# A change to a kernel

A Trainium2 kernel in Tile. Each change is traced through the code before it is run; then its result is given, and at the end why.

## The inputs

From the reference program:

~~~python
D_MODEL = 1024
BATCH = 1
SEQ = 512
DEPTH = 1
DEC_BATCH = 8
DEC_SEQ = 1
PAST_LEN = 4096
PAGE_SIZE = 128
RW_HEAD = 64
RW_HEADS = D_MODEL // RW_HEAD
D_RW = RW_HEADS * RW_HEAD
R_DECAY = 64
R_AAA = 64
R_GATE = 128
GN_EPS = 64e-5
D_LRU = D_MODEL
LRU_BLOCKS = 16
LRU_BS = D_LRU // LRU_BLOCKS
CONV_W = 4
LRU_C = 8.0
N_MEM = 256
XA_HEADS = 4
XA_HEAD = D_MODEL // XA_HEADS
D_FF = 4 * D_MODEL
ALPHA = (2 * DEPTH) ** 0.25
BETA = (8 * DEPTH) ** -0.25
LN_EPS = 1e-5
C_R = 0
C_K = C_R + D_RW
C_V = C_K + D_RW
C_W = C_V + D_RW
C_A = C_W + R_DECAY
C_G = C_A + R_AAA
N_SHIFT = C_G + R_GATE
C_U = N_SHIFT
C_Y = C_U + D_LRU
C_GATE = C_Y + D_LRU
N_IN = C_GATE + 2 * D_MODEL
kernel_name = 'rwkv7_rglru_gated_hybrid_step'
~~~

The reference program's inputs, by name, type and shape:

~~~text
x_prompt: float32 [1, 512, 1024]
x_sample: float32 [8, 1, 1024]
mem_prompt: float32 [1, 256, 1024]
cache_mem_k: float32 [1, 8, 256, 4, 256]
cache_mem_v: float32 [1, 8, 256, 4, 256]
state_rwkv: float32 [1, 8, 16, 64, 64]
state_rwkv_shift: float32 [1, 8, 3328]
state_lru_h: float32 [1, 8, 1024]
state_lru_conv: float32 [1, 8, 3, 1024]
w_in: float32 [1, 1024, 7424]
mu_shift: float32 [1, 3328]
rw_w0: float32 [1, 1024]
rw_w2: float32 [1, 64, 1024]
rw_a0: float32 [1, 1024]
rw_a2: float32 [1, 64, 1024]
rw_g2: float32 [1, 128, 1024]
rw_k_k: float32 [1, 16, 64]
rw_k_a: float32 [1, 16, 64]
rw_r_k: float32 [1, 16, 64]
rw_lnx_g: float32 [1, 16, 64]
rw_lnx_b: float32 [1, 16, 64]
rw_proj: float32 [1, 1024, 1024]
lru_conv_w: float32 [1, 4, 1024]
lru_conv_b: float32 [1, 1024]
lru_wa: float32 [1, 16, 64, 64]
lru_ba: float32 [1, 1024]
lru_wx: float32 [1, 16, 64, 64]
lru_bx: float32 [1, 1024]
lru_lambda: float32 [1, 1024]
lru_proj: float32 [1, 1024, 1024]
mix_gate_b: float32 [1, 2, 1024]
w_out_mix: float32 [1, 1024, 1024]
ln1_g: float32 [1, 1024]
ln1_b: float32 [1, 1024]
xa_wq: float32 [1, 1024, 1024]
xa_wk: float32 [1, 1024, 1024]
xa_wv: float32 [1, 1024, 1024]
xa_wo: float32 [1, 1024, 1024]
ln2_g: float32 [1, 1024]
ln2_b: float32 [1, 1024]
mlp_up: float32 [1, 1024, 4096]
mlp_down: float32 [1, 4096, 1024]
ln3_g: float32 [1, 1024]
ln3_b: float32 [1, 1024]
~~~

## The kernel

This version passes the check below. Parts that the changes do not touch are left out, as marked.

~~~python
from contextlib import ExitStack, contextmanager
import math
import concourse.bass as bass
import concourse.tile as tile
from concourse import mybir
from concourse.masks import make_identity
F32 = mybir.dt.float32
F32R = mybir.dt.float32r
AF = mybir.ActivationFunctionType
OP = mybir.AluOpType
AX = mybir.AxisListType
PSUM = bass.MemoryType.PSUM
# ... lines 13 to 15 left out
S = 512
NB = 8
T = S + NB
# ... lines 19 to 31 left out
def build(tc, d, dbg=None):
    nc = tc.nc
    ACT, DVE, POOL, SP = nc.scalar, nc.vector, nc.gpsimd, nc.sync
# ... lines 35 to 51 left out
    ps_mm = root.enter_context(tc.tile_pool(name="ps_mm", bufs=2, space=PSUM))
# ... lines 53 to 55 left out
    wraw = root.enter_context(tc.tile_pool(name="wraw", bufs=2))
    wsp = root.enter_context(tc.tile_pool(name="wsp", bufs=3))
    def mmps():
        return ps_mm.tile([128, 2, 512], F32, tag="mm", name="mm")
# ... lines 60 to 72 left out
            raw = raws[-1].tile([128, *shape], F32, tag="wr", name="wr")
            SP.dma_start(out=raw, in_=src)
        h = pool.tile([128, *shape], F32R, tag="wh", name="wh")
# ... lines 76 to 79 left out
        DVE.tensor_tensor(l, raw, h.bitcast(F32), op=OP.subtract)
# ... lines 81 to 100 left out
        (wh, wl), (xh, xl) = w, x
# ... lines 102 to 189 left out
    LR = root.enter_context(tc.tile_pool(name="LR", bufs=1))
# ... lines 191 to 219 left out
    for g in range(ng):
        if g % 4 == 0:
            sg = LR.tile([128, T], F32, tag="ti" if g else "tr", name="sg")
# ... lines 223 to 314 left out
    def late_params():
# ... lines 316 to 321 left out
        sp = LR.tile([128, T], F32, tag="a0", name="sp")
        t = [sp[:, 8 * i:8 * i + 8] for i in range(6)]
        DVE.tensor_scalar(t[0], lam, -1.0, None, op0=OP.mult)
        DVE.tensor_tensor(t[1], t[0], lam, op=OP.min)
        DVE.tensor_scalar(t[0], t[0], 0.0, None, op0=OP.max)
        ACT.activation(t[2], t[1], AF.Exp)
        DVE.tensor_scalar(t[3], t[2], 2.0, None, op0=OP.add)
        DVE.reciprocal(t[4], t[3])
        DVE.tensor_tensor(t[2], t[2], t[4], op=OP.mult)
        DVE.tensor_tensor(t[3], t[2], t[2], op=OP.mult)
# ... lines 332 to 335 left out
        DVE.tensor_tensor(t[4], t[4], t[2], op=OP.mult)
        DVE.scalar_tensor_tensor(t[5], t[4], 2.0, t[0], op0=OP.mult, op1=OP.add)
        DVE.tensor_scalar(c4, t[5], -4.0, None, op0=OP.mult)
        DVE.tensor_scalar(c4h, t[5], 2.0, None, op0=OP.mult)
# ... lines 340 to 384 left out
        DVE.tensor_tensor(out, prev, cur, op=OP.subtract)
        DVE.tensor_tensor(out, out, mu, op=OP.mult)
        DVE.tensor_tensor(out, out, cur, op=OP.add)
    def et(tag, bufs=None, pool=None):
        if pool is LR:
            return LR.tile([128, T], F32, tag=tag, name=tag)[:, 0:S]
# ... lines 391 to 394 left out
    def u_code(ti):
        cd = cd2 if ti == 25 else LR.tile([128, T], F32, tag="ya", name="cd1")
# ... lines 397 to 430 left out
    def u_L(i):
        def run_y(w):
            p = mm_full(w, X)
            ya, yb = et("ya", pool=LR), et("yb", pool=LR)
# ... lines 435 to 442 left out
        def run_u(w):
# ... lines 444 to 450 left out
            xt_ = LR.tile([128, T], F32, tag="xc", name="xc")
            xc = xt_[:, 0:S]
            ACT.copy(v2(ut[:, 3:S + 3]), p[:, :, 0:HA])
            ACT.activation(v2(xc), p[:, :, 0:HA], AF.Identity, scale=par("conv_w", 24 + i),
# ... lines 455 to 459 left out
            for jj in range(3):
                cw = par("conv_w", 8 * jj + i)
                DVE.scalar_tensor_tensor(xc, ut[:, jj:jj + S], cw, xc, op0=OP.mult, op1=OP.add)
                DVE.scalar_tensor_tensor(xt_[:, S:T], CB[:, :, jj, i], cw, xt_[:, S:T], op0=OP.mult, op1=OP.add)
            POOL.tensor_copy(SX[:, i, :], xt_[:, S:T])
            def gates():
                tr, ti = et("tr", pool=LR), et("ti", pool=LR)
# ... lines 467 to 473 left out
                DVE.scalar_tensor_tensor(xc, ti, 1.0, xc, op0=OP.add, op1=OP.mult)
                a0 = et("a0", pool=LR)
                ACT.activation(a0, tr, AF.Exp, scale=c4[:, i:i + 1], bias=c4[:, i:i + 1])
                ACT.activation(tr, tr, AF.Tanh, scale=c4h[:, i:i + 1], bias=c4h[:, i:i + 1])
                yield
                DVE.scalar_tensor_tensor(tr, a0, 1.0, tr, op0=OP.add, op1=OP.mult)
                DVE.tensor_scalar(a0, tr, -1.0, 1.0, op0=OP.mult, op1=OP.add)
                DVE.scalar_tensor_tensor(tr, a0, 1.0, tr, op0=OP.add, op1=OP.mult)
# ... lines 482 to 484 left out
                DVE.scalar_tensor_tensor(xc, xc, 0.5, tr, op0=OP.mult, op1=OP.mult)
                DVE.tensor_tensor_scan(ti, a0, xc, 0.0, op0=OP.mult, op1=OP.add)
# ... lines 487 to 550 left out
        DVE.tensor_tensor(kp, kp, k, op=OP.mult)
        yield
        DVE.tensor_tensor(bk[:, :, 1, :], ch(kp), ch(s1), op=OP.mult)
        DVE.scalar_tensor_tensor(kk, sq, 256.0, kk, op0=OP.mult, op1=OP.mult)
        yield
        DVE.tensor_tensor(ic, kk, ic, op=OP.mult)
# ... lines 557 to 611 left out
        DVE.tensor_tensor(bv, p, v, op=OP.mult)
# ... lines 613 to 632 left out
        DVE.transpose(out=T1.rearrange("p h c -> p c h"), in_=Tm[0:32].rearrange("p i c -> p c i"))
# ... lines 634 to 724 left out
    def stage_GN(J, hl=None):
        Q = [pair[2 * J], pair[2 * J + 1]]
        sqs = []
        for s, q in enumerate(Q):
# ... lines 729 to 733 left out
            sqs.append(et("a0", pool=LR) if s else et("v0") if J == 3 else
# ... lines 735 to 754 left out
            else:
                ACT.copy(hl[0][:, j, 0:S], y)
                DVE.tensor_tensor(hl[1][:, j, 0:S], y, hl[0][:, j, 0:S].bitcast(F32), op=OP.subtract)
            yield
    def bc(ap, n=NB):
        return ap.unsqueeze(2).to_broadcast([128, ap.shape[1], n])
    def slot(t, i, n=1):
        return t[:, 64 * i:64 * (i + n)].rearrange("p (j b) -> p j b", b=NB)
    def sample_lru():
        z = LR.tile([128, T], F32, tag="xc", name="sl")
        yb, t1, t2, t3 = (slot(z, i) for i in range(4))
        tc.keep_in_program_order(ACT.activation(t1, SY, AF.Square, scale=GC))
        DVE.scalar_tensor_tensor(t1, t1, 1.0, SY, op0=OP.add, op1=OP.mult)
        tc.keep_in_program_order(ACT.activation(t1, t1, AF.Tanh, scale=GS))
        DVE.scalar_tensor_tensor(yb, t1, 1.0, SY, op0=OP.add, op1=OP.mult)
        DVE.scalar_tensor_tensor(t1, SR, 1.0, bc(c4), op0=OP.add, op1=OP.mult)
        tc.keep_in_program_order(ACT.activation(t2, t1, AF.Exp))
        tc.keep_in_program_order(ACT.activation(t1, t1, AF.Tanh, scale=-0.5))
        DVE.scalar_tensor_tensor(t1, t2, 1.0, t1, op0=OP.add, op1=OP.mult)
        DVE.tensor_scalar(t2, t1, -1.0, 1.0, op0=OP.mult, op1=OP.add)
        DVE.scalar_tensor_tensor(t1, t2, 1.0, t1, op0=OP.add, op1=OP.mult)
        tc.keep_in_program_order(ACT.activation(t1, t1, AF.Ln, bias=tiny))
        tc.keep_in_program_order(ACT.activation(t1, t1, AF.Exp, scale=0.5))
        DVE.scalar_tensor_tensor(t3, SI, 1.0, SX, op0=OP.add, op1=OP.mult)
        DVE.scalar_tensor_tensor(t3, t3, 0.5, t1, op0=OP.mult, op1=OP.mult)
        h0 = par("h0", 0, 64).rearrange("p (b t) -> p t b", b=NB)
        DVE.tensor_tensor(t2, t2, h0, op=OP.mult)
        DVE.tensor_tensor(t2, t2, t3, op=OP.add)
        DVE.scalar_tensor_tensor(lin_s, yb, 0.5, t2, op0=OP.mult, op1=OP.mult)
        DVE.tensor_copy(HOUT[:, 1:9, :].rearrange("p b t -> p t b"), t2)
        POOL.tensor_copy(COUT[:, 1:9, 0:2, :], CB[:, :, 1:3, :])
        POOL.tensor_copy(COUT[:, 1:9, 2, :].rearrange("p b t -> p t b"), SU)
    sv_d = dram.tile([6, 64, 128], F32, name="sv_d")
    ysm_d = dram.tile([128, 64], F32, name="ysm_d")
    sr = {}
    def sample_vectors():
        m0, m1 = mst
        x3 = m0[:, 0:192].rearrange("p (j b) -> p j b", b=NB)
        t4, kk0, sq, icl, kp = (slot(m0, i) for i in range(3, 8))
        VS = m1[:, 0:384].rearrange("p (q b j) -> p q b j", q=6, b=NB)
        bvs = slot(m1, 6)
        sample_shift(x3, 0, 24)
        rs, ks_, vs = x3[:, 0:8], x3[:, 8:16], x3[:, 16:24]
        def vsv(q):
            return VS[:, q].rearrange("p b j -> p j b")
        DVE.tensor_scalar(t4, SLW[:, 0], 1.0, None, op0=OP.add)
        ACT.activation(vsv(1), t4, AF.Exp, scale=KAPPA)
        DVE.tensor_scalar(icl, SLW[:, 1], 0.5, 0.5, op0=OP.mult, op1=OP.add)
        DVE.tensor_tensor(kk0, ks_, bc(par("rw_k_k", 0, 8)), op=OP.mult)
        DVE.tensor_tensor(sq, kk0, kk0, op=OP.mult)
        yield
        p = ps1()
        PE.matmul(p[:, 0:64], bd1, sq.rearrange("p j b -> p (j b)"), start=True, stop=True)
        DVE.tensor_scalar(sq, p[:, 0:64].rearrange("p (j b) -> p j b", b=NB), 1e-24, None, op0=OP.max)
        ACT.activation(sq, sq, AF.Ln, scale=65536.0)
        ACT.activation(sq, sq, AF.Exp, scale=-0.5)
        DVE.scalar_tensor_tensor(kk0, sq, 256.0, kk0, op0=OP.mult, op1=OP.mult)
        DVE.tensor_scalar(vsv(0), kk0, -1.0, None, op0=OP.mult)
        DVE.tensor_tensor(vsv(2), kk0, icl, op=OP.mult)
        DVE.tensor_tensor(icl, icl, bc(par("rw_k_a", 0, 8)), op=OP.mult)
        DVE.tensor_tensor(icl, icl, bc(oka), op=OP.add)
        DVE.tensor_tensor(kp, icl, ks_, op=OP.mult)
        DVE.tensor_copy(vsv(3), kp)
        DVE.tensor_copy(vsv(4), vs)
        DVE.tensor_copy(vsv(5), rs)
        DVE.tensor_tensor(kp, kp, rs, op=OP.mult)
        DVE.tensor_tensor(kp, kp, bc(par("rw_r_k", 0, 8)), op=OP.mult)
        yield
        p = ps1()
        PE.matmul(p[:, 0:64], bd1, kp.rearrange("p j b -> p (j b)"), start=True, stop=True)
        DVE.tensor_tensor(bvs, p[:, 0:64].rearrange("p (j b) -> p j b", b=NB), vs, op=OP.mult)
        for g, n in ((0, 4), (4, 2)):
            p = ps1()
            for q in range(n):
                PE.transpose(p[0:64, q * 128:(q + 1) * 128], VS[:, g + q].rearrange("p b j -> p (b j)"), ident)
            VT = ut_[g // 4][0:64, 0:n * 128]
            ACT.copy(VT, p[0:64, 0:n * 128])
            SP.dma_start(out=sv_d[g:g + n].rearrange("q r n -> r q n"), in_=VT.rearrange("p (q n) -> p q n", q=n))
        SV = LR.tile([128, T], F32, tag="xc", name="SV")[:, 0:384].rearrange("p (q n) -> p q n", q=6)
        SP.dma_start(out=SV, in_=sv_d.rearrange("q r (h n) -> (r h) q n", h=2))
# ... lines 835 to 841 stand in the diff
    def sample_step(i):
        SV, sa, sb = sr["SV"], sr["sa"], sr["sb"]
        n = slice(8 * i, 8 * i + 8)
        def rows(t):
            return t[:, 0:512].rearrange("p (v k) -> p v k", k=64)
        St = rows(LR.tile([128, T], F32, tag=("tr", "ti", "a0")[i % 3], name="st"))
        if i % 3 == 0:
            P1, kv_ = (rows(E.tile([128, 512], F32, tag=f"v{a}", name="sp")) for a in range(2))
        else:
            P = Cp.tile([128, 2, 512], F32, tag="Am" if i % 3 == 1 else "Tm", name="sp")
            P1, kv_ = rows(P[:, 0]), rows(P[:, 1])
        POOL.dma_start(out=St, in_=d["state_rwkv"][0, :, :, n, :].rearrange("b h v k -> (b h) v k"))
        def kax(q):
            return SV[:, q:q + 1, :].to_broadcast([128, 8, 64])
        def vax(ap):
            return ap.unsqueeze(2).to_broadcast([128, 8, 64])
        POOL.tensor_tensor(kv_, kax(3), vax(SV[:, 4, n]), op=OP.mult)
        POOL.tensor_tensor(P1, St, kax(0), op=OP.mult)
        POOL.tensor_tensor(St, St, kax(1), op=OP.mult)
        def rest():
            Sn = rows(E.tile([128, 512], F32, tag="ic", name="sn", bufs=2))
            DVE.tensor_reduce(sa[:, n], P1, axis=AX.X, op=OP.add)
            DVE.tensor_tensor(P1, St, kax(5), op=OP.mult)
            DVE.tensor_tensor(Sn, kax(2), vax(sa[:, n]), op=OP.mult)
            DVE.tensor_reduce(sb[:, n], P1, axis=AX.X, op=OP.add)
            (POOL if i in (1, 7) else DVE).tensor_tensor(St, St, kv_, op=OP.add)
            DVE.tensor_tensor(Sn, Sn, St, op=OP.add)
            def store():
                SP.dma_start(out=d["s_rw"][0, :, :, n, :].rearrange("b h v k -> (b h) v k"), in_=Sn)
            return store
        return rest
    steps, stores = [], []
    def sample_steps(c):
        if stores:
            stores.pop(0)()
        if 1 < c:
            stores.append(steps.pop(0)())
        if c < 8:
            steps.append(sample_step(c))
    def sample_rows():
        sa, sb, dots = sr["sa"], sr["sb"], sr["dots"]
        DVE.scalar_tensor_tensor(sb, sa, dots[:, 0:1], sb, op0=OP.mult, op1=OP.add)
        DVE.scalar_tensor_tensor(sb, sr["SV"][:, 4], dots[:, 1:2], sb, op0=OP.mult, op1=OP.add)
        SP.dma_start(out=ysm_d, in_=sb)
        yv = ysm_d.rearrange("(b h) v -> b (h v)", b=NB)
        sr["ytk"] = []
        for g in range(2):
            ytk = LR.tile([128, T], F32, tag="tr" if g else "ti", name="ytk")[0:NB, 0:512]
            POOL.dma_start(out=ytk, in_=yv[:, 512 * g:512 * g + 512])
            sr["ytk"].append(ytk)
    def sample_feat():
        p = ps1()
        for g, ytk in enumerate(sr["ytk"]):
            for j in range(4):
                PE.transpose(p[:, (4 * g + j) * NB:(4 * g + j + 1) * NB], ytk[:, j * 128:(j + 1) * 128],
                             ident[0:NB, 0:NB])
        sq, kp = sr["sq"], sr["kp"]
        ACT.copy(sq.rearrange("p j b -> p (j b)"), p[:, 0:64])
    def sample_norm(hl):
        sq, kp = sr["sq"], sr["kp"]
        p = ps1()
        PE.matmul(p[:, 0:64], bd64, sq.rearrange("p j b -> p (j b)"), start=True, stop=True)
        DVE.tensor_tensor(sq, sq, p[:, 0:64].rearrange("p (j b) -> p j b", b=NB), op=OP.subtract)
        ACT.activation(kp, sq, AF.Square)
        p = ps1()
        PE.matmul(p[:, 0:64], bd64, kp.rearrange("p j b -> p (j b)"), start=True, stop=True)
        ACT.activation(kp, p[:, 0:64].rearrange("p (j b) -> p j b", b=NB), AF.Ln, bias=eps_gn)
        ACT.activation(kp, kp, AF.Exp, scale=-0.5)
        DVE.tensor_tensor(sq, sq, kp, op=OP.mult)
        DVE.tensor_tensor(sq, sq, bc(par("rw_lnx_g", 0, 8)), op=OP.mult)
        DVE.tensor_tensor(sq, sq, bc(par("rw_lnx_b", 0, 8)), op=OP.add)
        DVE.tensor_tensor(sq, sq, sr["bvs"], op=OP.add)
        DVE.tensor_tensor(sq, sq, SLW[:, 2], op=OP.mult)
        ACT.copy(hl[0][:, :, S:T], sq)
        DVE.tensor_tensor(hl[1][:, :, S:T], sq, hl[0][:, :, S:T].bitcast(F32), op=OP.subtract)
    def state_outs():
        rows_ = (("p_shift", 26, d["p_shift"].rearrange("o b (t p) -> (o b t) p", p=128)),
                 ("s_shift", 208, d["s_shift"].rearrange("o b (t p) -> (o b t) p", p=128)),
                 ("p_h", 8, d["p_h"].rearrange("o b (t p) -> (o b t) p", p=128)),
                 ("s_h", 64, d["s_h"].rearrange("o b (t p) -> (o b t) p", p=128)),
                 ("p_conv", 24, d["p_conv"].rearrange("o b j (t p) -> (o b j t) p", p=128)),
                 ("s_conv", 192, d["s_conv"].rearrange("o b j (t p) -> (o b j t) p", p=128)))
        ot = []
        for g in range(5):
            n = min(128, 522 - g * 128)
            if g % 4 == 0:
                p = ps1()
                t = LR.tile([128, T], F32, tag="tr" if g else "ti", name="ot")
# ... lines 930 to 943 left out
    pin_ = tc.keep_in_program_order
    def lin_load(k):
        t = LR.tile([128, T], F32, tag=("tr", "ti", "a0", "ya", "yb")[k % 5], name="rw")[:, 0:S]
        POOL.dma_start(out=t, in_=lin_d[k])
        lin[k] = t
    def lin_split(k):
        t = lin.pop(k)
        pin_(ACT.copy(xH[:, k, 0:S], t))
        pin_(DVE.tensor_tensor(xL[:, k, 0:S], t, xH[:, k, 0:S].bitcast(F32), op=OP.subtract))
        if k + 5 < KT:
            lin_load(k + 5)
    def lin_samples():
        pin_(ACT.copy(xH[:, :, S:T], lin_s))
        pin_(DVE.tensor_tensor(xL[:, :, S:T], lin_s, xH[:, :, S:T].bitcast(F32), op=OP.subtract))
    def u_lru(i):
        def run(w):
            t = LR.tile([128, T], F32, tag="ya" if i % 2 else "yb", name="gl")
# ... lines 961 to 1018 left out
    u_code(25)
    u_W(0)
    gs = [8, 9, 10, 11, 12, 13, 14, 15, 0, 1, 2, 3, 4, 5, 6, 7]
    def u_Gs(n):
        for _ in range(n):
            u_G(gs.pop(0))
    u_L(0)
    u_L(1)
    u_Gs(2)
    C2U = ("kGKGGrv", "GKGkrv", "kKrv")
    CHU = ("LLVR", "LLRV", "LLRV")
    FILL = ((3, 4, 8, 18, 20, 21, 22), (3, 7, 9, 16, 28, 31), (3, 13, 23, 28))
    for J in range(3):
        j = 2 * J + 2
        for c in C2U[J] + CHU[J] + "GGG":
            if c == "L":
                u_L(j)
                j += 1
            elif c == "G":
                u_Gs(1)
            else:
                u_rkv("rkv".index(c.lower()), 2 * J + 2 + c.isupper())
    CHU = [c.replace("L", "LL") for c in CHU]
    for i in range(KT):
        u_kv("xa_wk", i)
    for i in range(4):
        u_kv("xa_wv", i)
    for i in range(KT):
        u_lru(i)
    for i in range(4, KT):
        u_kv("xa_wv", i)
    n0 = len(units)
    prep(AHEAD)
    adv(4)
    late_params()
    adv(4)
    for i in range(KT):
        t = LR.tile([128, T], F32, tag="ya" if i % 2 else "yb", name="xf")
        POOL.tensor_tensor(t, xH[:, i, :].bitcast(F32), xL[:, i, :].bitcast(F32), op=OP.add)
        POOL.dma_start(out=x_d[i], in_=t)
    queue = side["queue"].append
    queue(stage_E1(0))
    adv(4)
    queue(stage_E2(0))
    for J in range(4):
        queue(stage_E3(2 * J))
        adv(1)
        drain()
        stage_C1(2 * J)
        queue(stage_E2(2 * J + 1))
        queue(stage_E3(2 * J + 1))
        adv(1)
        drain()
        stage_C1(2 * J + 1)
        if J < 3:
            stage_C2(J, {i: adv for i in FILL[J]})
            side["chain"] = stage_chain(J)
            side["every"] = (16, 16, 13)[J]
            queue(stage_E1(J + 1))
            n = len(CHU[J])
            adv(n - (2, 4, 4)[J])
            drain()
            queue(stage_E2(2 * J + 2))
            adv((2, 4, 4)[J])
            drain("chain")
            drain()
            queue(stage_GN(J))
            adv((1, 1, 1)[J])
    flush()
    mem_load()
    for k in range(5):
        lin_load(k)
    mem_rows()
    sv = sample_vectors()
    next(sv)
    def fills(n, *fs):
        def run():
            adv(n)
            for f in fs:
                f()
# ... lines 1099 to 1105 stand in the diff
        F3[i] = fills(1)
    stage_C2(3, F3)
    side["every"] = 15
    side["chain"] = stage_chain(3)
# ... lines 1110 to 1115 stand in the diff
    sample_rows()
    Cs.close()
    R = ExitStack()
    act2 = R.enter_context(tc.tile_pool(name="act2", bufs=1, reuse_waits="tile", side="right"))
    hl2 = act2.tile([128, KT, T], F32R, name="hl2")
    hl3 = act2.tile([128, KT, T], F32R, name="hl3")
    Y = (hl2, hl3)
    for i in range(6):
        t = LR.tile([128, T], F32, tag="ya" if i % 2 else "yb", name="rw")[:, 0:S]
        POOL.dma_start(out=t, in_=yrw_d[i])
        ACT.copy(hl2[:, i, 0:S], t)
        DVE.tensor_tensor(hl3[:, i, 0:S], t, hl2[:, i, 0:S].bitcast(F32), op=OP.subtract)
    side["queue"].append(stage_GN(3, Y))
    adv(1)
    drain()
    adv(1)
    sample_feat()
    adv(1)
    sample_norm(Y)
    state_outs()
    while state["run"] < n0:
        adv(1)
    flush()
    A.close()
    B = ExitStack()
    act = B.enter_context(tc.tile_pool(name="act", bufs=1, reuse_waits="tile"))
    ff0 = act.tile([128, KT, T], F32, name="ff0")
    q = act.tile([128, KT, T], F32, name="ff2")
    wx = B.enter_context(tc.tile_pool(name="wx", bufs=1, reuse_waits="tile"))
    raws[:] = [wraw, wraw, B.enter_context(tc.tile_pool(name="wraw2", bufs=1, reuse_waits="tile"))]
    sel = act.tile([64, KT, NB], F32, name="sel")
    DVE.tensor_reduce(sel[:, 0], ident[0:64, 0:64].rearrange("p (j b) -> p b j", b=NB), axis=AX.X, op=OP.add)
    DVE.tensor_scalar(sel[:, 0], sel[:, 0], 1.0 / KT, None, op0=OP.mult)
    DVE.tensor_copy(sel[:, 1:KT], sel[:, 0].unsqueeze(1).to_broadcast([64, KT - 1, NB]))
    avg = sel.rearrange("p j b -> p (j b)")
    state["x"] = [wx, None]
    B1 = ExitStack()
    kv = {}
    lnp = B.enter_context(tc.tile_pool(name="lnp", bufs=2, reuse_waits="tile"))
    at = B1.enter_context(tc.tile_pool(name="at", bufs=2, reuse_waits="tile", side="right"))
    def u_rw(i):
        def run(w, half=None):
            t = LR.tile([128, T], F32, tag="tr" if i % 2 else "ti", name="gt")
            m = LR.tile([128, T], F32, tag="a0" if i % 2 else "xc", name="m1")
            POOL.dma_start(out=t, in_=gat_d[i])
            POOL.dma_start(out=m, in_=m1_d[i])
            def epi(v, p):
                DVE.scalar_tensor_tensor(v(t), v(t), 1.0, p, op0=OP.add, op1=OP.mult)
                DVE.tensor_tensor(t, t, m, op=OP.add)
                ACT.activation(xH[:, i, :], t, AF.Identity, scale=0.5)
                DVE.scalar_tensor_tensor(xL[:, i, :], t, 0.5, xH[:, i, :].bitcast(F32),
                                         op0=OP.mult, op1=OP.subtract)
            prod(w, Y, half, epi)
        wunit("rw_proj", i * 128, run)
    def u_mix(i):
        def run(w, half=None):
            t = LR.tile([128, T], F32, tag="ya" if i % 2 else "yb", name="xr")
            cs = slice(0, T) if half is None else HS[half]
            POOL.dma_start(out=t[:, cs], in_=x_d[i][:, cs])
            def epi(v, p):
                DVE.scalar_tensor_tensor(v(ff0[:, i, :]), v(t), ALPHA, p, op0=OP.mult, op1=OP.add)
            prod(w, X, half, epi)
        wunit("w_out_mix", i * 128, run, (0, 0, 0, 0, 0, 1, 2, 2)[i])
    SCALE = XD ** -0.5
    def u_q(i):
        def run(w, half=None):
            def epi(v, p):
                ACT.activation(v(q[:, i, :]), p, AF.Identity, scale=-SCALE)
            prod(w, Y, half, epi)
        wunit("xa_wq", i * 128, run, int(i == 3))
    begun = {}
    def wo_begin(*n):
        for i in n:
            u = units[n_wo + i]
            prep(n_wo + i + 1)
            if i == 0:
                begun["t"] = (mmps(), mmps())
            begun[i] = begun["t"][i % 2][:, i // 2, 0:HA]
            mm3(begun[i], u[4], X, KK[:4], HS[0], last=False)
    def u_wo(i):
# ... lines 1196 to 1219 left out
        DVE.bn_aggr(out=mv[0:n, 0:2], in_=st[0:n])
# ... lines 1221 to 1224 left out
    def ln_tok(z, t0, n, par_):
        pp, mv = ln_stats(z, t0, n)
        xn = []
        for h in range(2):
            t = LR.tile([128, T], F32, tag=(("tr", "ti"), ("a0", "xc"))[par_][h], name="xn")[:, 0:512]
# ... lines 1230 to 1247 left out
        DVE.bn_stats(out=st, in_=p[0:64, 0:128])
        mv = lnp.tile([64, 6], F32, tag="smv", name="smv", bufs=1)
        DVE.bn_aggr(out=mv[:, 0:2], in_=st)
# ... lines 1251 to 1294 left out
        DVE.tensor_tensor(o, o, bc(b), op=OP.add)
# ... lines 1296 to 1371 left out
    def prompt_attention(h):
        eT = []
        pt = [psc(0), psc(1)]
        for t in range(4):
# ... lines 1376 to 1379 left out
            e = LR.tile([128, T], F32, tag="ya" if t % 2 else "yb", name="e")[:, 0:N_MEM]
# ... lines 1381 to 1383 left out
        for m in range(2):
            t = LR.tile([128, T], F32, tag=(("tr", "ti"), ("a0", "xc"))[h % 2][m], name="eT")[:, 0:S]
# ... lines 1386 to 1396 left out
    def u_up(f, i):
        def run(w, half=None):
            hd = X[f % 2]
            r = LR.tile([128, T], F32, tag="ya" if i % 2 else "yb", name="r")
# ... lines 1401 to 1414 left out
            ring.append((p.tile([128, KT, 128], F32R, tag="wh", name="wh"),
                         p.tile([128, KT, 128], F32R, tag="wl", name="wl")))
# ... lines 1417 to 1426 left out
            raw = raw.tile([128, *shape], F32, tag="wr", name="wr")
# ... lines 1428 to 1453 left out
    def u_pair(f, ip):
        c0 = f * 512 + ip * 256
        n0_ = len(blocks)
        def load():
# ... lines 1458 to 1460 left out
            s1, s2, s3, s4 = (LR.tile([128, T], F32, tag=tg, name="ws")[:, 0:512].rearrange("p (k n) -> p k n", k=4)
                              for tg in ("tr", "ti", "a0", "xc"))
# ... lines 1463 to 1470 left out
        def run():
# ... lines 1472 to 1474 left out
            ya, yb = (LR.tile([128, T], F32, tag=tg, name="r").rearrange("p (h n) -> p h n", h=2) for tg in ("ya", "yb"))
# ... lines 1476 to 1511 left out
    def y_sums(z):
# ... lines 1513 to 1516 left out
        ra, rb = ([LR.tile([128, T], F32, tag=tg, name="ts").rearrange("p (k n) -> p k n", k=2) for tg in tags]
                  for tags in (("tr", "a0"), ("ti", "xc")))
# ... lines 1519 to 1541 left out
    def u_up2(f, i):
# ... lines 1543 to 1550 left out
        def run(mid=None):
            hd = X[f % 2]
            r = v2(LR.tile([128, T], F32, tag="ya" if i % 2 else "yb", name="r"))
# ... lines 1554 to 1669 left out
    at = C_.enter_context(tc.tile_pool(name="cp", bufs=2, reuse_waits="tile"))
# ... lines 1671 to 1684 left out
    def ln_out(half):
# ... lines 1686 to 1691 left out
        for i, t0 in enumerate((256 * half, 256 * half + 128)):
            last = half and i
            pp, mv = ln_stats(z3, t0, n, last)
            for h in range(2):
                hs = slice(512 * h, 512 * h + 512)
                t = LR.tile([128, T], F32, tag=(("tr", "ti"), ("a0", "xc"))[i % 2][h], name="xn")[:, 0:512]
# ... lines 1698 to 1741 left out
~~~

## The check

Each version is built for the chip and then run in the instruction-level simulator with its race detector on. The run must end, and the outputs must be finite and agree with the reference within bounds. A version can fail by a data race, a semaphore race, a deadlock, NaN or inf, wrong values, a read of memory that it has not written, or a refusal by the build. The simulator fills memory that was never written with NaN and refuses most reads of bytes that still belong to an earlier tile. Tile gives a tile its slot at its first write; tiles of one tag take their slots in the order in which the code first writes them, while other ready work may be reordered; a deadlock over slots is found when the kernel is built.

## Change 1, to the kernel above

~~~diff
--- before.py
+++ after.py
@@ -835,7 +835,7 @@
         sr.update(SV=SV, sa=m1[:, 448:512], sb=m1[:, 0:64], dots=m1[:, 64:66], bvs=bvs, sq=sq, kp=kp)
     def sample_rank1():
         SV = sr["SV"]
-        t = LR.tile([128, T], F32, tag="a0", name="srk")
+        t = LR.tile([128, T], F32, tag="xc", name="srk")
         for o, q_ in ((0, 2), (1, 3)):
             DVE.tensor_tensor(t[:, 64 * o:64 * o + 64], SV[:, q_], SV[:, 5], op=OP.mult)
             DVE.tensor_reduce(sr["dots"][:, o:o + 1], t[:, 64 * o:64 * o + 64], axis=AX.X, op=OP.add)
@@ -1099,7 +1099,7 @@
         return run
     step = lambda: next(sv, None)
     F3 = {2: fills(0, sample_lru), 12: fills(1, step), 17: fills(0, lin_samples), 25: fills(1, step),
-          26: sample_rank1, 32: fills(2, lambda: sample_steps(0))}
+          32: fills(2, lambda: sample_steps(0))}
     for k in range(KT):
         F3[(4, 5, 7, 8, 10, 11, 13, 14)[k]] = lambda k=k: lin_split(k)
     for i in (6, 9, 15, 18, 21, 24, 28, 30):
@@ -1110,6 +1110,8 @@
     for c in range(9):
         adv(int(c < 8))
         sample_steps(c + 1)
+        if c == 0:
+            sample_rank1()
     drain("chain")
     drain()
     stores.pop(0)()
~~~

### Trace

1. The hunks, in order.
 - Hunk 1: in `sample_rank1`, the tile `srk` moves from tag `"a0"` to tag `"xc"` of pool `LR`. Shape `[128, T]` F32 is unchanged, and columns 0 to 127 are used.
 - Hunk 2: entry `26: sample_rank1` leaves the `F3` dictionary.
 - Hunk 3: in the loop `for c in range(9)`, `sample_rank1()` is called once at c = 0, after `adv(1)` and `sample_steps(1)`.

2. Names and order for hunks 2 and 3. `sample_rank1` needs `sr["SV"]` and `sr["dots"]`, which `sr.update(...)` sets at the end of `sample_vectors`. The generator has two yields: `next(sv)` runs to the first, `12: fills(1, step)` to the second, and `25: fills(1, step)` to the end. So `sr` is filled by fill 25, before fill 32 calls `sample_steps(0)` and before the later loop. The names exist. The readers of `dots` are in `sample_rows()`, after the loop, so the results are still traced before use.

3. Does the later call disturb `dots`? `dots=m1[:, 64:66]`, `sb=m1[:, 0:64]` and `sa=m1[:, 448:512]` are disjoint columns. At c = 0, `sample_steps(1)` pops nothing: `if 1 < c` is false, so it only appends `sample_step(1)`. The first `rest()` comes at c = 1 of the loop, through `sample_steps(2)`. VS also occupied `m1[:, 0:384]`, but its transposes were traced earlier, in `sample_vectors`, so dependency tracking orders them first. Nothing fails here.

4. The operands of the first new write: `DVE.tensor_tensor(t[:, 64 * o:64 * o + 64], SV[:, q_], SV[:, 5], op=OP.mult)`. Both inputs are F32 in SBUF, start at partition 0 and have 64 columns; the output is F32 in SBUF. The Trainium skill's Vector page warns about two SBUF inputs starting in different quadrants; these start in the same one. The instruction is legal.

5. Freeing `"a0"`: `sample_step(2)` takes `("tr", "ti", "a0")[2 % 3]`, that is `"a0"`. Without `srk` there, that tag has one tile fewer, which eases it.

6. Who holds `"xc"`? `LR = ... tc.tile_pool(name="LR", bufs=1)`, so the tag has one slot. `sample_lru` took it as `sl` in fill 2. Then `SV = LR.tile([128, T], F32, tag="xc", name="SV")[:, 0:384]...` takes it in fill 25, and is first written by `SP.dma_start(out=SV, in_=sv_d...)`. The next printed tile of the tag is now `srk`.

7. Can `srk` get the slot? Its first write, at o = 0, is the product `SV[:, 2] * SV[:, 5]`. A slot passes on only when the earlier tile is released, and that release depends on all accessors of the tile. For `SV` they include:
 - this very instruction, which reads `SV[:, 2]` and `SV[:, 5]`;
 - the o = 1 product, reading `SV[:, 3]` and `SV[:, 5]`, which also writes `srk`;
 - `sample_step(2)` to `sample_step(7)`, through `kax(0)`, `kax(1)`, `kax(3)` and `vax(SV[:, 4, n])`, traced after `sample_rank1()`;
 - the `rest()` calls, with `kax(5)` and `kax(2)`;
 - `sample_rows`, with `sr["SV"][:, 4]`.
 So the product waits for the release of `SV`, and that release waits for the product. The cycle closes on a single instruction.

8. Could an in-place view avoid it? `srk` comes from a separate `LR.tile` call, not from a slice of `SV`, so it needs a slot of its own. `SV` fills 384 of the 520 columns, but the unused columns are not offered to another tile of the tag; slots are whole, and there is one. Could reordering help? Other ready work may move, but the product cannot precede its own slot, and `SV`'s release cannot precede its readers. No schedule exists.

9. Might it show instead as a stale read of `SV` by the steps after c = 0? That would need the slot to be handed over while accessors of `SV` remain. The release depends on all of them, so the overwrite never takes place; the build is stuck first.

10. Remaining use of `"xc"`: `u_rw` takes it for odd/even `m1` tiles only after the sample stage closes, so it adds nothing earlier. The left-out lines cannot remove a cycle formed wholly by printed lines.

11. Weighing: moving the call is harmless, and freeing `"a0"` is harmless. The move to `"xc"` asks the one-slot tag for a second tile whose first write reads the live first tile. This is certain on every schedule, and the forecast is a slot deadlock found when the kernel is built.

Verdict before the run: it deadlocks (chance of passing: 2 in 100).

### Result

The version deadlocked.

~~~text
DeadlockException: Deadlock detected!
Tile srk_7195 (needed by I-7196, InstTensorTensor from kernel.py::840) is waiting for a slot of tag 'xc' of pool 'LR' (bufs=1); all of that tag's slots are held by SV_6843.
Tile m1_8458 (needed by I-8460, InstDMACopy from kernel.py::1163) is waiting for a slot of tag 'a0' of pool 'LR' (bufs=1); all of that tag's slots are held by m1_8332.
Tile xr_8909 (needed by I-8910, InstDMACopy from kernel.py::1176) is waiting for a slot of tag 'yb' of pool 'LR' (bufs=1); all of that tag's slots are held by xr_8787.
Tile xr_8944 (needed by I-8945, InstDMACopy from kernel.py::1176) is waiting for a slot of tag 'ya' of pool 'LR' (bufs=1); all of that tag's slots are held by xr_8845.
Tile wr_8514 (needed by I-8515, InstDMACopy from kernel.py::74) is waiting for a slot of tag 'wr' (without tag= or offset=, a tile's tag is its name) of pool 'wraw' (bufs=2); all of that tag's slots are held by wr_8325, wr_8388.
Tile wh_8327 (needed by I-8329, InstTensorCopy from kernel.py::77) is waiting for a slot of tag 'wh' (without tag= or offset=, a tile's tag is its name) of pool 'wsp' (bufs=3); all of that tag's slots are held by wh_8252, wh_8258, wh_8264.
Tile mm_8398 (needed by I-8399, InstMatmult from kernel.py::39) is waiting for a slot of tag 'mm' (without tag= or offset=, a tile's tag is its name) of pool 'ps_mm' (bufs=2); all of that tag's slots are held by mm_8272, mm_8335.
Tile wr_8640 (needed by I-8641, InstDMACopy from kernel.py::74) is waiting for a slot of tag 'wr' (without tag= or offset=, a tile's tag is its name) of pool 'wraw2' (bufs=1); all of that tag's slots are held by wr_8451.
If the tiles on a line above must be live at the same time, raise bufs= for their tag or give some of them another tag.
  line 1740, in kernel: with tile.TileContext(nc) as tc:
~~~

## Trying a fix

Step 7 found it: `srk_7195`, needed by I-7196 at line 840, waits for the only `"xc"` slot, held by `SV_6843`. Scratch outside that tag must be supplied; columns 128 to 255 of `m1`, dead after the `VS` transposes, keep `"a0"` free and the later call.

~~~diff
--- before.py
+++ after.py
@@ -833,8 +833,9 @@
         SV = LR.tile([128, T], F32, tag="xc", name="SV")[:, 0:384].rearrange("p (q n) -> p q n", q=6)
         SP.dma_start(out=SV, in_=sv_d.rearrange("q r (h n) -> (r h) q n", h=2))
-        sr.update(SV=SV, sa=m1[:, 448:512], sb=m1[:, 0:64], dots=m1[:, 64:66], bvs=bvs, sq=sq, kp=kp)
+        sr.update(SV=SV, sa=m1[:, 448:512], sb=m1[:, 0:64], dots=m1[:, 64:66], bvs=bvs, sq=sq, kp=kp,
+                  srk=m1[:, 128:256])
     def sample_rank1():
         SV = sr["SV"]
-        t = LR.tile([128, T], F32, tag="xc", name="srk")
+        t = sr["srk"]
         for o, q_ in ((0, 2), (1, 3)):
             DVE.tensor_tensor(t[:, 64 * o:64 * o + 64], SV[:, q_], SV[:, 5], op=OP.mult)
~~~

With no new tile, the products need no slot, so the cycle on `SV` disappears. Columns 128 to 255 avoid `sb`, `dots`, `bvs` at 384 to 447 and `sa`, and `m1` stays live for those anyway. The overwritten `VS` columns are read last by transposes traced earlier, which the products await. The remaining risk is a left-out user of `m1`, or a fault hidden by the deadlock in the later call; both look small. Chance of passing: 92 in 100.

The patched version passed the check.

The run confirms that the slot cycle on `SV` is gone and that the later `sample_rank1()` call passes; no run took that call alone, and the patched version was not run on a chip. The patch cures the fault for the check. It gives up a separate `srk` tile and hunk 1's tag `"xc"`, but `"a0"` stays free. The products already follow the `VS` transposes through `sv_d` and `SV`, so no extra order is evident. The word "must" before the patch is too strict: the message also offers raising `bufs=` for the tag, and columns 384 to 511 of the `SV` tile, which no printed line uses, could serve as a view that needs no new slot. Neither was run.

## Why change 1 failed

The rule that decides the case comes from Tile's slot handling: a tile takes its slot at its first write, a tag shares `bufs` slots, and a slot passes on only after every accessor of the earlier tile. Before the change, `srk` had tag `"a0"`, so its first write did not need the slot of the tile that it read. The message's other lines are likely instructions queued behind the stuck one.

On a chip. The build stops while the instructions are being ordered, so no program exists and nothing reaches a chip.

The trace in hindsight. The deciding step is 7. The message names its pair, which also settles the doubts of steps 8 and 9: no reordering helps, and no stale read comes first. Step 10 is incomplete: "Remaining use of `"xc"`: `u_rw` takes it" omits five later printed takers, `ln_tok`, `prompt_attention`, `u_pair`, `y_sums` and `ln_out`. All are written after the sample stage, so its conclusion stands. Its "odd/even" is loose too: in `u_rw` only an even `i` takes `"xc"`, and an odd one takes `"a0"`. The run of the patched version showed no second fault behind the deadlock, which agrees with steps 2 and 3 on the later call.

To carry over. When a scratch tile moves to a tag whose slots are all held, check the accesses of the tiles that hold them. If each of those tiles has an access that is the new tile's first write, or that must wait for it, no slot can be released and the write never starts. With `bufs=1` one such access is enough; here it is the first write itself.
